# A change to a kernel

A Trainium2 kernel in raw Bass. Each change is traced through the code before it is run; then its result is given, and at the end why.

## The inputs

From the reference program:

~~~python
D_MODEL = 1024
BATCH = 1
SEQ = 256
DEPTH = 2
MEM_LEN = 256
HEAD_DIM = 64
ROPE_THETA = 10000.0
NORM_EPS = 1e-6
BLOCK = 128
SWA_HEADS = 8
SWA_KV_HEADS = 2
SWA_WINDOW = 128
MLA_HEADS = 8
MLA_Q_RANK = 384
MLA_KV_RANK = 256
MLA_NOPE_DIM = 64
MLA_ROPE_DIM = 32
MLA_V_DIM = 64
A_Q = SWA_HEADS * HEAD_DIM
A_KV = SWA_KV_HEADS * HEAD_DIM
EVEN_IN = A_Q + 2 * A_KV + MLA_Q_RANK + MLA_KV_RANK + MLA_ROPE_DIM
EVEN_SPLITS = [A_Q, A_Q + A_KV, A_Q + 2 * A_KV, A_Q + 2 * A_KV + MLA_Q_RANK,
               A_Q + 2 * A_KV + MLA_Q_RANK + MLA_KV_RANK]
EVEN_OUT = SWA_HEADS * HEAD_DIM + MLA_HEADS * MLA_V_DIM
DIL_HEADS = D_MODEL // HEAD_DIM
DIL_PATTERNS = ((128, 1), (512, 4), (2048, 16))
X_HEADS = 4
X_HEAD_DIM = 128
FFN_HIDDEN = -(-8 * D_MODEL // (3 * 256)) * 256
GRID_W = 64
CTX_LEN = 256
EPS = 1e-6
POOL_WINDOWS = (2, 4, 8, 16)
POOL_GROUPS = 4
POOL_GROUP_DIM = D_MODEL // 16
POOL_WIDTH = POOL_GROUPS * POOL_GROUP_DIM
SGU_CHUNK = 128
SGU_HEADS = 4
NA_KH = 8
def setup_inputs(seed=0):
    out = dict(first_inputs(seed))
    for name, value in second_inputs(seed + 1).items():
        if name != "x":
            out[name + "_2"] = value
    return out
def setup_inputs(seed=0):
    import zlib
    import numpy as np
    out = dict(_drawn_inputs(seed))
    spreads = {}
    factors = {'l0_mix_norm': 8.0,
     'l0_sinks': 7.463,
     'l0_q_norm': 8.0,
     'l0_kv_norm': 8.0,
     'l0_x_norm': 8.0,
     'l0_mem_norm': 8.0,
     'l0_ffn_norm': 6.231,
     'l1_mix_norm': 8.0,
     'l1_x_norm': 8.0,
     'l1_mem_norm': 8.0,
     'l1_ffn_norm': 6.571,
     'ctx_2': 21.48,
     'pool_scale_2': 2.708,
     'na_rpb_2': 7.528,
     'c_ctx_2': 8.0}
    for name, (base, spread) in spreads.items():
        noise = np.random.default_rng([zlib.crc32(name.encode()), seed]).standard_normal(out[name].shape)
        drawn = base * np.exp(spread * noise) if base else spread * noise
        out[name] = jnp.asarray(drawn.astype(out[name].dtype))
    for name, factor in factors.items():
        out[name] = (out[name] * factor).astype(out[name].dtype)
    return out
~~~

## The kernel

This version passes the check below. Parts that the changes do not touch are left out, as marked.

~~~python
from contextlib import ExitStack
import numpy as np
import concourse.bass as bass
from concourse import mybir
F32 = mybir.dt.float32
F32R = mybir.dt.float32r
I32 = mybir.dt.int32
ACT = mybir.ActivationFunctionType
ALU = mybir.AluOpType
AX = mybir.AxisListType
P = 128
D = 1024
KD = D // P
S = 256
NB = S // P
NEG = -1.0e30
# ... lines 17 to 20 left out
BANK = 512
SLOT = 2048
RING, PIECE, NFULL = 2 * SLOT, 1024, 8
NSPLIT = 2
# ... lines 25 to 31 stand in the diff
NCONST = _at
NFIRST = CONST_COLS["rot64"][0]
VEC_A = [("l0_mix_norm", 8), ("l0_x_norm", 8), ("l0_mem_norm", 8), ("l0_ffn_norm", 8),
# ... lines 35 to 41 left out
        at = base
# ... lines 43 to 47 left out
def constants():
    c = np.zeros((P, NCONST), np.float32)
    def put(name, a):
        lo, hi = CONST_COLS[name]
        c[:, lo:hi] = a
    put("ident", np.eye(P))
    put("ones", 1.0)
# ... lines 55 to 61 stand in the diff
    for j in range(16):
# ... lines 63 to 73 stand in the diff
    put("window", np.tile(np.where(inside, 0.0, NEG), (2, 4)))
    t = np.arange(S)
    inv = (np.float32(10000.0) ** (-np.arange(16, dtype=np.float32) / np.float32(16))).astype(np.float32)
    row_a = (t // 64).astype(np.float32)[:, None] * inv
    col_a = (t % 64).astype(np.float32)[:, None] * inv
# ... lines 79 to 87 stand in the diff
    put("freq_mla", f)
    spread = np.zeros((P, 4, P))
    for g in range(4):
        spread[32 * g, g] = 1.0
    put("spread", spread.reshape(P, 4 * P))
    return c
def masks():
# ... lines 95 to 98 left out
    n = np.zeros((S, S))
    for window, dil in ((128, 1), (512, 4), (2048, 16)):
        n += (d >= 0) & (d % dil == 0) & (d <= window // dil * dil)
    dil = np.where(n > 0, np.log(np.maximum(n, 1.0)), NEG)
    m = np.stack([causal, swa, dil]).reshape(3, NB, P, S).transpose(2, 0, 1, 3)
    return np.ascontiguousarray(m.reshape(P, 3 * BANK)).astype(np.float32)
def pool_matrices():
    t = np.arange(S)
    a = np.zeros((4, S, S))
    for g, w in enumerate((2, 4, 8, 16)):
        lo, hi = np.clip(t - w // 2, 0, S), np.clip(t + w - w // 2, 0, S)
# ... lines 110 to 113 left out
def build(nc, A, out):
    vcol = vec_columns()
    ctx = ExitStack()
    with ctx:
        def sb(name, shape, dt=F32):
            return ctx.enter_context(nc.sbuf_tensor(name, shape, dt))
        def sem(name):
            return ctx.enter_context(nc.semaphore(name))
# ... lines 122 to 124 left out
        RAW = sb("raw", [P, RING])
# ... lines 126 to 129 left out
        MASK = sb("mask", [P, 3 * BANK])
        CST = sb("cst", [P, NCONST])
        ROPE = sb("rope", [P, 4, S])
        SM = sb("scores", [P, 4, BANK])
        RSTD = sb("rstd", [P, 2 * S])
        PT = sb("probs_t", [P, 2, 2, BANK])
# ... lines 136 to 145 left out
        PST = ctx.enter_context(nc.psum_tensor("pst", [P, BANK], F32))
# ... lines 147 to 152 left out
        def const(name, rows=P):
            lo, hi = CONST_COLS[name]
            return CST[0:rows, lo:hi]
        ident, ones = const("ident"), const("ones")
        row_of_two = [bass.AP(tensor=ident.tensor, offset=ident.offset + e, ap=[[ident.ap[0][0], 2], [0, 64]])
                      for e in range(2)]
        def view(t, base, shape, p0=0, p1=P):
            n = 1
            for x in t.shape[1:]:
                n *= x
            dims, step = [], 1
            for k in reversed(shape):
                dims.insert(0, [step, k])
                step *= k
# ... lines 167 to 172 stand in the diff
            def __init__(self, high, low):
                self.high, self.low = high, low
            def tokens(self, lo, hi):
                return Pair(self.high[:, :, lo:hi], self.low[:, :, lo:hi])
            def tiles(self, lo, hi):
                return Pair(self.high[:, lo:hi, :], self.low[:, lo:hi, :])
# ... lines 179 to 188 left out
        def hr(base, tiles, T):
            return Pair(view(HR, base, (tiles, T)), view(HR, 4096 + base, (tiles, T)))
# ... lines 191 to 244 left out
        def part(src, base, n, at=0):
# ... lines 246 to 361 left out
        pieces, raw_at, landed, after, arrivals = {}, {}, {}, {}, []
# ... lines 363 to 383 left out
        def two_blocks(q, k, mask, v, dst, dv, h, sink=None, past=False):
            lo = 64 * (h % 2) if dv == 64 else 0
# ... lines 386 to 396 left out
        causal, swa, dil = (MASK[:, BANK * i:BANK * (i + 1)] for i in range(3))
# ... lines 398 to 431 left out
        def prob_slots(tasks):
            wide = [MASK[:, 0:BANK], MASK[:, BANK:2 * BANK]] if tasks[0]["nq"] == 1 else []
# ... lines 434 to 444 left out
        cols_full = sem("cols_full")
        cols_free = sem("cols_free")
# ... lines 447 to 452 stand in the diff
        sq_done = sem("sq_done")
        root_done = sem("root_done")
# ... lines 455 to 458 left out
        stored = sem("stored")
# ... lines 460 to 462 left out
        rot_done = sem("rot_done")
# ... lines 464 to 488 left out
        rotated = {}
# ... lines 490 to 495 left out
        def banks(m, T):
            per = BANK // T
            return [list(range(i, min(i + per, m))) for i in range(0, m, per)]
        def arrive(eng):
            eng.drain().then_inc(phase, 1)
        def join(eng, state):
            state["phase"] += 4
            eng.wait_ge(phase, state["phase"])
# ... lines 504 to 512 left out
        sin64, cos64, sin_mla, cos_mla = (table(lambda i: ROPE[:, i, :], i) for i in range(4))
        sin_axial, cos_axial = table(const, "sin_axial"), table(const, "cos_axial")
        swa_raw = [q_t(4, S)[:, 2 * i:2 * i + 2, :] for i in range(2)] + [swa_k]
        mla_raw = [mq[0:96, 2 * i:2 * i + 2, :] for i in range(4)] + [kr]
        dil_raw = [t(8, S)[:, 2 * i:2 * i + 2, :] for t in (q_t, k_t) for i in range(4)]
        na_raw = lambda T: [t(4, n)[:, 2 * i:2 * i + 2, 0:S] for t, n in ((q_t, T), (k_t, 2 * S)) for i in range(2)]
# ... lines 519 to 536 left out
        def _(pe):
# ... lines 538 to 554 left out
            def bank():
                g = st["acc"]
                st["acc"] += 1
                if g >= 4:
                    pe.wait_ge(acc_free[g % 4], g // 4)
                return PSACC[g % 4]
            def need(n):
                if n > waited[0]:
                    pe.wait_ge(stored, n)
# ... lines 564 to 571 left out
            def arriving(groups, ready):
                kt = len(groups[0][0][1])
                for k in range(kt):
                    need(ready(k))
                    for outs in groups:
# ... lines 577 to 581 left out
                        if k == kt - 1:
                            ins.then_inc(acc_full, 1)
# ... lines 584 to 586 left out
            def side_by_side(n, src, kt=KD, ready=None):
                for i in range(n):
                    wh, wl = grid(take(kt, 2 * P), kt, 2 * P)
                    tiles = ([bank(), bank()],) if ready is not None and i == 0 else ([None], [None])
                    for n_group, group in enumerate(tiles):
                        if group[0] is None:
                            group[0] = bank()
                        for k in range(kt):
# ... lines 595 to 598 left out
                            for j, b in enumerate(group):
# ... lines 600 to 605 left out
                                else:
                                    mm(b[:, 0:S], wl[:, k, c], high, start=False, stop=False)
                                    ins = mm(out, wh[:, k, c], two, start=False, stop=k == kt - 1)
                                    if k == kt - 1:
                                        ins.then_inc(acc_full, 1)
                    used()
            def groups_of(groups, ready):
                if ready is None:
                    for g in groups:
                        for dst, triples in g(bank()):
                            ins = product(dst, triples)
                        ins.then_inc(acc_full, 1)
                else:
                    arriving([g(bank()) for g in groups], ready)
            def turned(w, cols, src, kt, T, M=P, ready=None):
                wh, wl = w
                def group(m):
                    return lambda b: [
                        (b[0:M, T * j:T * j + T],
                         [((wh[:, k, cols[i]:cols[i] + M], wl[:, k, cols[i]:cols[i] + M]),
                           (src.high[:, k, 0:T], src.low[:, k, 0:T])) for k in range(kt)])
                        for j, i in enumerate(m)]
                groups_of([group(m) for m in banks(len(cols), T)], ready)
# ... lines 629 to 702 left out
            def mean_square(sq, nt, T, busy=0):
# ... lines 704 to 712 left out
                ins.then_inc(acc_full, 1)
            def spread(T, at=0, dst=PST, to=None, column=False):
                w, sel = T // 4, const("spread")
                to = at if to is None else to
                st["spread"] += 1
                pe.wait_ge(root_done, st["spread"])
# ... lines 719 to 721 left out
                if column:
                    for j in range(4):
                        lo = w * (j % 2)
# ... lines 725 to 730 left out
            def copied(g):
                pe.wait_ge(acc_free[g % 4], g // 4 + 1)
            def rotate(raw, rot, name, g):
                copied(g)
                for r in raw:
                    rotated.setdefault(name, []).append(st["acc"])
                    st["rope"] += 1
                    b = bank()
                    p0, n = r.start_partition(), r.shape[0]
                    for j in range(r.shape[1]):
                        ins = mm(b[p0:p0 + n, S * j:S * j + S], rot[p0:p0 + n, p0:p0 + n], r[:, j, :],
                                 start=True, stop=True)
                    ins.then_inc(acc_full, 1)
            def attention(tasks, mods=0, lead=None, tail=None, keys=None, ropes=None, late=None, busy={}):
# ... lines 745 to 768 left out
                def output(j):
# ... lines 770 to 774 left out
                    for n in range(kb):
                        for e in range(2):
                            t = tasks[2 * j + e]
                            lo, dv, c = t["at"]
                            v, at, w, to = t["sums"][n]
# ... lines 780 to 785 left out
                pe.wait_ge(rope_done, turned_by if ropes is None else ropes)
# ... lines 787 to 793 left out
                for j in range(pairs + 2):
# ... lines 795 to 797 left out
                    if j + 1 < pairs:
                        keep_busy(busy.get((j, "scores"), 0), PSO)
                        if j == 0:
                            copied(have - 1)
                            pe.wait_ge(rope_done, turned_by)
                        if j + 1 == late:
                            pe.wait_ge(rope_done, st["rope"])
# ... lines 805 to 824 left out
            def heads_product(stores):
# ... lines 826 to 836 left out
                def rest():
                    part(3, KD).then_inc(acc_full, 1)
# ... lines 839 to 861 left out
            def last_product(src, step):
# ... lines 863 to 880 left out
                ins.then_inc(acc_full, 1)
# ... lines 882 to 890 left out
            def turn_in(src):
                for j in range(4):
# ... lines 893 to 897 left out
                    ins.then_inc(acc_full, 1)
# ... lines 899 to 908 left out
            nc.tensor.transpose(b[:, 128:244], raw_vec[0:116, 1, :], ident[0:116, 0:116]).then_inc(acc_full, 1)
# ... lines 910 to 913 left out
            for l in range(2):
                ready = one_by_one() if l else by_tile(S)
                st["store"] += 4
                if l == 0:
# ... lines 918 to 932 left out
                    product(b[0:96, S:2 * S], [((wh[:, k, 64:160], wl[:, k, 64:160]),
                                                (AT[:, 0, k, 0:S], AT[:, 1, k, 0:S])) for k in range(KD)])\
                        .then_inc(acc_full, 1)
# ... lines 936 to 947 left out
                    ins.then_inc(acc_full, 1)
# ... lines 949 to 962 left out
                    def mla_lead():
# ... lines 964 to 967 left out
                        for t in range(NB):
                            c = slice(P * t, P * t + P)
                            b = bank()
                            product(b[:].rearrange("p (h d) -> p h d", h=8),
                                    [((ckvn.high[:, k, c], ckvn.low[:, k, c]), (heads(wh, k), heads(wl, k)))
                                     for k in range(2)]).then_inc(acc_full, 1)
                        used()
                    st["store"] += 1
                    attention(swa_tasks + mla_tasks, MODS, lead=mla_lead, tail=heads_product, late=SWA_H // 2,
                              keys=st["acc"] - 3, busy={(1, "scores"): 9, (2, "turn"): 7})
                else:
                    out = []
                    for i in range(10):
# ... lines 981 to 985 left out
                        if i == 0:
                            mean_square(sq1, KD, S)
# ... lines 988 to 994 stand in the diff
                side_by_side(3, ot)
                project(1, at_pair.tokens(S, 2 * S))
                mean_square(sq1, KD, S)
                project(1, at_pair.tokens(S, 2 * S))
                spread(S)
                values(1, blocks=(2, 3))
                project(2, at_pair, ready=by_tile(S))
                attention(x_tasks, lead=lambda: values(1, blocks=(2, 3)), keys=st["acc"] - 2, busy={(2, "turn"): 15})
# ... lines 1003 to 1020 left out
                        st["store"] += tiles // 2
# ... lines 1022 to 1032 left out
            for l in range(2):
                T = 2 * S if l == 0 else S
                blocks = list(range(T // P))
                if l == 0:
# ... lines 1037 to 1048 left out
                    ins.then_inc(acc_full, 1)
# ... lines 1050 to 1062 left out
                ins.then_inc(acc_full, 1)
# ... lines 1064 to 1071 left out
                for s in range(T // S):
# ... lines 1073 to 1079 left out
                    ins.then_inc(acc_full, 1)
                if l:
                    spread(S, at=S)
                for s in range(T // S):
                    g0 = st["acc"] - T // S
                    pe.wait_ge(acc_free[g0 % 4], g0 // 4 + 1)
# ... lines 1086 to 1088 left out
                    ins.then_inc(acc_full, 1)
                pe.wait_ge(ln_done, 4 if l == 0 else 6)
                for s in range(T // S):
# ... lines 1092 to 1100 left out
                    ins.then_inc(acc_full, 1)
                st["store"] += 2 * (T // S) + (4 if l else 0)
                for i in range(5):
                    if l and i == 2:
                        need(st["store"])
                    if i < 4:
                        project(1, at_pair, T if i < 2 else 2 * S)
# ... lines 1108 to 1121 stand in the diff
                pe.wait_ge(cols_free, st["pair"])
                for src, kt in ((pot(T), 2), (sot(T), 2), (ot_na(T), 4)):
                    for m in range(KD):
# ... lines 1125 to 1129 left out
                        else:
                            w = take(8, P)
                            turned(grid(w, 8, P), [0], at_pair, KD, T)
                        turned(grid(w, kt, P, base=8 * P), [0], src, kt, T)
# ... lines 1134 to 1149 left out
                pe.wait_ge(max_done, st["task"])
# ... lines 1151 to 1165 left out
                        st["store"] += tiles * T // BANK
# ... lines 1167 to 1181 left out
                                turn_out(m - 1, st["acc"] - 3)
                        if last:
                            turn_out(3, st["acc"] - 1)
# ... lines 1185 to 1191 stand in the diff
            def skew():
                pool.wait_ge(o_full, st["task"])
                nc.gpsimd.memset(lines, 0.0).then_inc(pad_zero, 1)
# ... lines 1195 to 1199 left out
                for i in range(16):
                    pool.wait_ge(w_low, split_pieces[ffn_split[0] + 2 * i - 1])
                    l, j = i // 8, i % 8
# ... lines 1203 to 1210 stand in the diff
            def attention(tasks, lead=None):
                slots, first = prob_slots(tasks), st["task"]
                for n, t in enumerate(tasks):
# ... lines 1214 to 1217 left out
                    nc.gpsimd.tensor_scalar(p, p, STAT[:, n % len(slots), 6:7], None, ALU.mult).then_inc(p_done, 1)
                st["task"] += len(tasks)
            def bias(l):
# ... lines 1221 to 1229 left out
                win = const("window")
                for i in range(NB * NA_H):
                    pool.wait_ge(w_low, split_pieces[bias_split[l] + i])
                    row = BIAS[:, i // NA_H, i % NA_H, :]
                    nc.gpsimd.tensor_tensor(row, row, win, ALU.add).then_inc(bias_done, 1)
            pool.wait_ge(sin_done, 1)
            rope(swa_raw, cos64, "swa")
# ... lines 1237 to 1243 stand in the diff
            for l in range(2):
                if l:
# ... lines 1246 to 1257 stand in the diff
                    (first_in, A["vec_a"], raw_vec[0:117, 0, :]), (first_in, A["vec_b"], raw_vec[0:116, 1, :]),
                    (first_in, A["consts"][:, P:NFIRST], CST[:, P:NFIRST]),
                    (const_in, bass.AP(tensor=A["positions"].tensor, offset=0, ap=[[0, P], [1, S]]),
# ... lines 1261 to 1263 left out
            def bank():
                g = st["acc"]
                st["acc"] += 1
                act.wait_ge(acc_full, g + 1)
                return PSACC[g % 4], acc_free[g % 4]
# ... lines 1269 to 1274 left out
            def split(n=1):
                for _ in range(n):
                    s = st["split"]
                    if s >= len(split_ids):
                        return
                    st["split"] += 1
                    u = split_ids[s]
                    if s >= NSPLIT:
                        act.wait_ge(*split_free[s - NSPLIT])
                    for n in range(len(pieces[u])):
                        split_piece(s, n)
            def copy_out(dst, src=lambda b: b[:, 0:BANK], scale=1.0):
                b, free = bank()
                nc.scalar.activation(dst, src(b), ACT.Copy, scale=scale).then_inc(free, 1)
            def second_halves(dst):
# ... lines 1290 to 1295 stand in the diff
            def squares(src, sq, nt, T, res=False):
                nc.scalar.activation(SCRATCH[:, st["roots"] % 11:st["roots"] % 11 + 1], EPSC[:], ACT.Sqrt)
                st["roots"] += 1
                for k in range(nt):
                    if res:
                        g = st["res"][k * len(st["res"]) // nt]
                        act.wait_ge(acc_free[g % 4], g // 4 + 1)
                    nc.scalar.activation(sq[:, k, 0:T], src[:, k, 0:T], ACT.Square).then_inc(sq_done, 1)
            def residual_squares(units, sq, T, gain=None):
                nc.scalar.activation(SCRATCH[:, st["roots"] % 11:st["roots"] % 11 + 1], EPSC[:], ACT.Sqrt)
                st["roots"] += 1
                n = 8
                for u in range(units):
                    if u < units - 1:
                        split()
                    for i in range(n * u // units, n * (u + 1) // units):
                        g = st["acc"] + i
                        act.wait_ge(acc_free[g % 4], g // 4 + 1)
# ... lines 1314 to 1317 left out
            def half_squares(s, g, k0):
                act.wait_ge(acc_free[g % 4], g // 4 + 1)
                for k in (k0, k0 + 1):
                    nc.scalar.activation(sq_half[s][:, k, :], XC[:, k, S * s:S * s + S], ACT.Square).then_inc(sq_done, 1)
            def gained_highs(units, gain, n=4):
                nc.scalar.activation(SCRATCH[:, st["roots"] % 11:st["roots"] % 11 + 1], EPSC[:], ACT.Sqrt)
                st["roots"] += 1
                for u in range(units):
                    if u < units - 1:
                        split()
                    for i in range(n * u // units, n * (u + 1) // units):
                        g = st["acc"] + i
                        act.wait_ge(acc_free[g % 4], g // 4 + 1)
# ... lines 1331 to 1372 left out
            def attention(tasks, mods=0, lead=None):
# ... lines 1374 to 1389 left out
                def probs(n):
# ... lines 1391 to 1396 left out
                    nc.scalar.activation(PT[:, j % 2, n % 2, 0:w], b[:, 0:w], ACT.Copy).then_inc(t_copied, 1)
# ... lines 1398 to 1455 left out
            for l in range(2):
# ... lines 1457 to 1512 left out
                else:
                    g = st["acc"]
# ... lines 1515 to 1526 stand in the diff
                        for t in range(NB):
                            ins = nc.scalar.activation(v_dil[:, t, S * i:S * i + S], b[:, S * t:S * t + S], ACT.Copy,
# ... lines 1529 to 1535 stand in the diff
                residual(1)
                split()
# ... lines 1538 to 1560 left out
                for kind, c in ffn_turns:
                    tiles = FFN_CHUNKS[c][1]
                    if kind == "in":
                        for m in range(0, tiles, 2):
# ... lines 1565 to 1573 left out
                            act.wait_ge(stored, st["store"] - 1)
# ... lines 1575 to 1604 left out
            for l in range(2):
# ... lines 1606 to 1630 left out
                for s in range(T // S):
                    g = st["acc"]
                    st["acc"] += 1
                    highs([pot(T).tokens(S * s, S * s + S)], ready=(acc_free[g % 4], g // 4 + 1))
                if l:
                    shifted_highs(1, 0, S, mem_chunks()[0:2], 1, 0)
                for s in range(T // S):
                    g = st["acc"]
                    st["acc"] += 1
                    highs([sot(T).tokens(S * s, S * s + S)], ready=(acc_free[g % 4], g // 4 + 1))
                if l:
                    shifted_highs(1, 0, S, mem_chunks()[2:4], 1, 4)
                for i in range(2):
# ... lines 1644 to 1660 stand in the diff
                    for m in range(KD):
                        b, free = bank()
                        i = st["sig"]
                        if b3 or m >= 2:
                            g = st["acc"] - 1 - 3
                            act.wait_ge(acc_free[g % 4], g // 4 + 1)
# ... lines 1667 to 1678 left out
                for kind, c in ffn2_turns(T):
                    if kind == "in":
                        for m in range(0, tiles, 2):
# ... lines 1682 to 1687 left out
                            for n in banks(2, T) if l == 0 else ():
                                b, free = bank()
                                g, i = st["acc"] - 1, st["sig"]
                                if m or c or n[0]:
                                    act.wait_ge(stored, st["store"])
# ... lines 1693 to 1697 left out
                    else:
                        if l and (kind, c) == ffn2_turns(T)[-1]:
# ... lines 1700 to 1712 left out
                            for j in range(2):
# ... lines 1714 to 1716 left out
                                act.dma_start(out[0, P:2 * P, BANK * j:BANK * j + BANK], y).then_inc(out_sem, 16)
# ... lines 1718 to 1745 left out
                                split()
            act.wait_ge(out_sem, 32)
            assert st["split"] == len(split_ids)
# ... lines 1749 to 1755 stand in the diff
            BIG = 3.0e38
            def link(ins):
                st["chain"] += 1
                ins.then_inc(chain["dve"], 1)
                dve.wait_ge(chain["dve"], st["chain"])
            def bank():
                g = st["acc"]
                st["acc"] += 1
                dve.wait_ge(acc_full, g + 1)
                return PSACC[g % 4], acc_free[g % 4]
            def own(free):
                dve.wait_ge(free, (st["acc"] - 1) // 4 + 1)
            def split_piece(s, n):
# ... lines 1769 to 1772 left out
                r, c = raw_at[u, n], slice(w0, w0 + nw)
# ... lines 1774 to 1776 left out
            def split(n=1):
                for _ in range(n):
                    s = st["split"]
                    if s >= len(split_ids):
                        return
                    st["split"] += 1
                    for n in range(len(pieces[split_ids[s]])):
                        split_piece(s, n)
            def tmp_like(i, d):
                return view(PT, BANK * (2 + i % 2), tuple(d.shape[1:]))
            def low():
# ... lines 1788 to 1796 left out
                ins.then_inc(stored, 1)
            def room():
# ... lines 1799 to 1802 left out
                if i >= 2:
                    dve.wait_ge(stored, i - 1)
# ... lines 1805 to 1808 left out
            def inverted(T, at=0):
                g = st["acc"]
                st["acc"] += 1
                dve.wait_ge(acc_free[g % 4], g // 4 + 1)
                w = T // 4
                V.reciprocal(RSTD[:, at:at + w], RSTD[:, at:at + w]).then_inc(root_done, 1)
            def spreaded():
                st["spread"] += 1
                dve.wait_ge(spread_done, st["spread"])
# ... lines 1818 to 1884 left out
            def gained_low(m, gain):
                for k in m:
                    st["store"] += 1
                    dve.wait_ge(high_done, st["store"])
                    V.scalar_tensor_tensor(at_pair.low[:, k, 0:S], XC[:, k, 0:S], VEC[:, gain + k:gain + k + 1],
                                           at_pair.high[:, k, 0:S].bitcast(F32), ALU.mult, ALU.subtract)\
                        .then_inc(stored, 1)
# ... lines 1892 to 1896 left out
            def times_row(dst, g, scale=1.0):
                dve.wait_ge(acc_full, g + 1)
                V.scalar_tensor_tensor(dst, PSACC[g % 4][:].rearrange("p (a n) -> p a n", a=2), scale, RROW2, ALU.mult,
                                       ALU.mult).then_inc(acc_free[g % 4], 1)
# ... lines 1901 to 1911 left out
            def merged_low(T, k):
# ... lines 1913 to 1915 left out
                V.tensor_tensor(d.low[:, k, 0:T], y_t(T)[:, k, :], d.high[:, k, 0:T].bitcast(F32), ALU.subtract)\
                    .then_inc(stored, 1)
            def modulation(upto):
                while st["mod"] < upto:
# ... lines 1920 to 1926 left out
                    V.tensor_reduce(new, parts, AX.X, ALU.add).then_inc(cols_free, 1)
# ... lines 1928 to 1931 left out
            def late_op():
# ... lines 1933 to 1941 left out
                else:
                    dve.wait_ge(mod_added, st["added"] - vectors(q) + 1)
# ... lines 1944 to 1947 left out
            def late_known(upto):
                while st["known"] < upto:
# ... lines 1950 to 1953 left out
                    for s in range(vectors(q)):
                        cols = PSS[1][:, S * s:S * s + S].rearrange("p (c j r) -> p j c r", c=2, r=32)[:, :, :, 0]
                        ins = V.tensor_tensor(MODC[:, m:m + KD, s].rearrange("p (j c) -> p j c", c=2), cols,
                                              VEC[:, bm:bm + KD].rearrange("p (j c) -> p j c", c=2), ALU.add)
                    ins.then_inc(mod_known, 1)
                    dve.wait_ge(mod_known, q + 1)
            def turned(ins):
                st["turned"] += 1
                ins.then_inc(rope_done, 1)
                dve.wait_ge(rope_done, st["turned"])
            def key_turned():
                b, free = bank()
                V.tensor_tensor(kr_turned[:, 0, :], b[64:96, 0:S], sin_mla(kr)[:, 0, :], ALU.mult).then_inc(free, 1)
                st["rot"] += 1
                own(free)
            def key_spread():
# ... lines 1970 to 1975 stand in the diff
                    b, free = bank()
                    p0, n = r.start_partition(), r.shape[0]
                    m = r.shape[1]
                    rot = b[p0:p0 + n, 0:S * m].rearrange("p (a n) -> p a n", a=m)
                    tmp = TMP[p0:p0 + n, 0, 0:S * m].rearrange("p (a n) -> p a n", a=m)
                    V.tensor_tensor(tmp, rot, sinv(r), ALU.mult).then_inc(free, 1)
                    st["rot"] += 1
                    dve.wait_ge(rot_done, st["rot"])
                    own(free)
                    turned(V.tensor_tensor(r, r, tmp, ALU.add))
            def final_tiles(u):
# ... lines 1987 to 1989 left out
                for t in (1, 0):
                    if t == 0:
                        dve.wait_ge(fin_sq, 2 * u + 1)
                    c = slice(S * u, S * u + S)
                    V.tensor_tensor(out_nat[:, t, c], OUT_T[t][u // 2][:, S * (u % 2):S * (u % 2) + S], out_gain[:, c],
                                    ALU.mult).then_inc(fin_y, 1)
            def first_halves(dst):
                for j in range(2):
                    b, free = bank()
                    st["relu"] += 1
                    dve.wait_ge(relu_done, st["relu"])
                    half = dst[:, S * j:S * j + S]
                    V.tensor_tensor(half, half, b[:, 0:S], ALU.add).then_inc(free, 1)
# ... lines 2003 to 2039 left out
            def attention(tasks, mods=0, lead=None, both=False, between=()):
# ... lines 2041 to 2066 left out
                def inverse(n):
# ... lines 2068 to 2075 left out
                    if both:
                        p = slots[n % len(slots)][:, 0:S]
                        V.tensor_scalar(p, p, stat[:, 6:7], None, ALU.mult).then_inc(p_done, 1)
                    p, c = slots[n % len(slots)][:, S:2 * S], 5 + t["nq"]
                    V.tensor_scalar(p, p, stat[:, c:c + 1], None, ALU.mult).then_inc(p_done_dve, 1)
                def output(n):
                    d = tasks[n]["dst"]
                    if d is not None:
                        dve.wait_ge(high_done, st["store"] + 1)
                        st["store"] += 1
                        V.tensor_tensor(d.low[:, 0, :], out_bank(first, lots[n])[:, 0:S],
                                        d.high[:, 0, :].bitcast(F32), ALU.subtract).then_inc(stored, 1)
# ... lines 2088 to 2116 left out
            def angle(i):
# ... lines 2118 to 2121 left out
                ang = ROPE[:, i, :]
# ... lines 2123 to 2134 left out
            for k in range(KD):
                g = st["acc"] + k // 2
                dve.wait_ge(acc_free[g % 4], g // 4 + 1)
                V.tensor_tensor(sq_x[:, k, :], XC[:, k, 0:S], XC[:, k, 0:S], ALU.mult).then_inc(sq_done, 1)
            st["acc"] += 5
            for l in range(2):
                if l == 0:
# ... lines 2142 to 2178 left out
                    attention(swa_tasks + mla_tasks, MODS,
                              lead=lambda: rope(mla_raw[0:4], sin_mla),
                              between=(key_turned, key_spread))
                    st["acc"] += 2
                else:
# ... lines 2184 to 2190 left out
                    times_row(dil_raw[0], g, 64 ** -0.5)
                    for i in range(1, 10):
                        if i < 8:
                            times_row(dil_raw[i], st["acc"], 64 ** -0.5 if i < 4 else 1.0)
# ... lines 2195 to 2201 stand in the diff
                    st["acc"] += 2
                for m in banks(8, S):
                    if m[0]:
# ... lines 2205 to 2215 left out
                for m in banks(8, S):
# ... lines 2217 to 2223 left out
                for kind, c in ffn_turns:
                    tiles = FFN_CHUNKS[c][1]
                    if kind == "in":
                        for m in range(0, tiles, 2):
# ... lines 2228 to 2235 left out
                            V.tensor_tensor(gate, gate, RROW2, ALU.mult).then_inc(gate_scaled, 1)
# ... lines 2237 to 2243 left out
                            V.tensor_tensor(up, raw_gate, up, ALU.mult).then_inc(val_done, 1)
# ... lines 2245 to 2248 left out
                    else:
# ... lines 2250 to 2256 left out
                        raw = l == 0 and (kind, c) == ffn_turns[-1]
# ... lines 2258 to 2274 left out
            for l in range(2):
# ... lines 2276 to 2283 left out
                else:
# ... lines 2285 to 2288 left out
                    dve.wait_ge(acc_free[g % 4], g // 4 + 1)
# ... lines 2290 to 2295 left out
                for b in range(nb):
                    V.tensor_scalar(vs[:, b, :], vs[:, b, :], BN[:, b, 6:7], BN[:, b, 8:9], ALU.subtract,
                                    ALU.mult).then_inc(ln_done, 1)
# ... lines 2299 to 2312 left out
                for s in range(T // S):
# ... lines 2314 to 2317 left out
                    V.tensor_scalar(t[:, 1, :], b[:, S:2 * S], VEC[:, ps + 1:ps + 2], None, ALU.mult).then_inc(free, 1)
# ... lines 2319 to 2322 left out
                for s in range(T // S):
                    b, free = bank()
                    i = room()
                    c = slice(S * s, S * s + S)
                    V.tensor_tensor(TMP[:, i % 2, :].rearrange("p (a n) -> p a n", a=2),
                                    b[:, 0:BANK].rearrange("p (a n) -> p a n", a=2),
                                    u_t(T)[:, :, c], ALU.mult).then_inc(free, 1)
# ... lines 2330 to 2333 left out
                for i in range(5):
                    if i < 4:
# ... lines 2336 to 2342 stand in the diff
                mod_gain(l, 1)
                for b3 in range(3):
                    for m in range(KD):
                        g = st["acc"]
                        st["acc"] += 1
                        dve.wait_ge(acc_free[g % 4], g // 4 + 1)
# ... lines 2349 to 2352 left out
                        tmp = TMP[:, m % 2, 0:T]
# ... lines 2354 to 2357 left out
                        V.tensor_tensor(tmp if b3 else y, SM[:, i % 2, 0:T], b[:, 0:T], ALU.mult).then_inc(free, 1)
# ... lines 2359 to 2381 left out
                for kind, c in ffn2_turns(T):
                    if kind == "in":
                        for m in range(0, tiles, 2):
# ... lines 2385 to 2393 left out
                            for n in banks(2, T) if l == 0 else ():
                                b, free = bank()
                                st["relu"] += 1
                                dve.wait_ge(relu_done, st["relu"])
# ... lines 2398 to 2445 left out
            V.tensor_reduce(RCOL, STAT[:, 0:2, 0:4], AX.X, ALU.add).then_inc(fin_root, 1)
# ... lines 2447 to 2449 left out
            for j in range(2):
# ... lines 2451 to 2453 left out
                V.tensor_scalar(y, y, RCOL[:, 0:1], None, ALU.mult).then_inc(fin_half, 1)
            assert st["split"] == len(split_ids)
        @block.sync
        def _(sp):
            def rows(name):
                return A[name][0].rearrange("(b p) d -> p b d", p=P)
            def small_tables(l):
# ... lines 2461 to 2463 left out
                for g in range(4):
                    lo = 64 * (g % 2)
                    sp.dma_start(wpool[lo:lo + 64, g // 2, lo:lo + 64], A["w_pool_2"][l, g]).then_inc(b2_in, 16)
# ... lines 2467 to 2520 left out
~~~

## The check

Each version is built for the chip and then run in the instruction-level simulator with its race detector on. The run must end, and the outputs must be finite and agree with the reference within bounds. A version can fail by a data race, a semaphore race, a deadlock, NaN or inf, wrong values, a read of memory that it has not written, or a refusal by the build. The simulator fills memory that was never written with NaN and refuses most reads of bytes that still belong to an earlier tile.

## Change 1, to the kernel above

~~~diff
--- before.py
+++ after.py
@@ -25,7 +25,7 @@
 CONST_COLS = {}
 _at = 0
 for _name, _width in (("ident", 128), ("ones", 128), ("spread", 512), ("rot64", 128), ("rot_mla", 128),
-                      ("rot_axial", 128), ("window", 256), ("cos_axial", 256), ("sin_axial", 256), ("freq64", 1),
+                      ("window", 256), ("cos_axial", 256), ("sin_axial", 256), ("freq64", 1),
                       ("freq_mla", 1)):
     CONST_COLS[_name] = (_at, _at + _width)
     _at += _width
@@ -55,7 +55,7 @@
     rot64 = np.zeros((P, P))
     for h in range(2):
         for j in range(32):
-            rot64[h * 64 + j, h * 64 + 32 + j] = -1.0
+            rot64[h * 64 + j, h * 64 + 32 + j] = 1.0
             rot64[h * 64 + 32 + j, h * 64 + j] = 1.0
     put("rot64", rot64.T)
     rot_mla = np.zeros((P, P))
@@ -63,11 +63,6 @@
         rot_mla[64 + j, 80 + j] = -1.0
         rot_mla[80 + j, 64 + j] = 1.0
     put("rot_mla", rot_mla.T)
-    rot_axial = np.zeros((P, P))
-    for j in range(64):
-        rot_axial[2 * j, 2 * j + 1] = -1.0
-        rot_axial[2 * j + 1, 2 * j] = 1.0
-    put("rot_axial", rot_axial.T)
     col = np.arange(64)
     start = np.clip(col - 8, 0, 48)
     inside = (col[None, :] >= start[:, None]) & (col[None, :] < start[:, None] + 16)
@@ -79,9 +74,9 @@
     ang = np.concatenate([row_a, col_a], axis=1).T
     ang = np.tile(np.repeat(ang, 2, axis=0), (2, 1))
     put("cos_axial", np.cos(ang))
-    put("sin_axial", np.sin(ang))
+    put("sin_axial", np.sin(ang) * np.tile([-1.0, 1.0], P // 2)[:, None])
     inv32 = (np.float32(10000.0) ** (-np.arange(0, 64, 2, dtype=np.float32) / np.float32(64))).astype(np.float32)
-    put("freq64", np.tile(inv32, 4)[:, None])
+    put("freq64", np.concatenate([-inv32, inv32, -inv32, inv32])[:, None])
     inv16 = (np.float32(10000.0) ** (-np.arange(0, 32, 2, dtype=np.float32) / np.float32(32))).astype(np.float32)
     f = np.zeros((P, 1))
     f[64:96, 0] = np.tile(inv16, 2)
@@ -167,6 +162,7 @@
             assert base + step <= n
             return bass.AP(tensor=t[:].tensor, offset=p0 * n + base, ap=[[n, p1 - p0]] + dims)
         TMP = view(PT, 2 * BANK, (2, BANK))
+        OTHER = [view(PT, BANK * i, (2, S)) for i in range(2)]
         def wk(base, *shape, **kw):
             return view(WK, base, shape, **kw)
         class Pair:
@@ -447,6 +443,7 @@
         acc_full = sem("acc_full")
         acc_free = [sem(f"acc_free{i}") for i in range(4)]
         rope_done = sem("rope_done")
+        exchanged = sem("exchanged")
         bias_done = sem("bias_done")
         phase = sem("phase")
         chain = {e: sem("chain_" + e) for e in ("act", "dve", "pool")}
@@ -988,7 +985,7 @@
                         elif i == 1:
                             spread(S, column=True)
                         else:
-                            rotate(dil_raw[i - 2:i - 1], const("rot64"), "dil", out[i - 2])
+                            st["rope"] += 1
                     values(1)
                     attention(dil_tasks, MODS, lead=lambda: values(1), tail=heads_product, busy={(1, "scores"): 5, (1, "second"): 6})
                 pe.wait_ge(cols_free, st["pair"])
@@ -1108,14 +1105,13 @@
                     else:
                         values(1, blocks=[0, 1, 2, 3])
                     if i:
-                        rotate(na_raw(T)[i - 1:i], const("rot_axial"), f"na{l}",
-                               st["acc"] - 1 - (len(banks(2, T)) if i < 2 else 2))
+                        st["rope"] += 1
                 gates = []
                 def gate_tail(stores):
                     gates.append(take(8, P))
                     turned(grid(gates[0], 8, P), [0], at_pair, KD, T)
                 attention(na_tasks(l), 0 if l else MODS, lead=lambda: values(1, blocks=[0, 1, 2, 3]), tail=gate_tail,
-                          keys=st["acc"] - 3, ropes=st["rope"] - 1)
+                          keys=st["acc"] - 2, ropes=st["rope"] - 1)
                 if l == 0:
                     bias_split.append(st["split"] + 1)
                 need(st["store"] - (8 if l == 0 else 4))
@@ -1185,7 +1181,7 @@
             assert st["unit"] == len(order)
         @block.gpsimd
         def _(pool):
-            st = {"phase": 0, "rot": 0, "task": 0, "acc": 0}
+            st = {"phase": 0, "rot": 0, "task": 0, "acc": 0, "swaps": 0}
             go = lambda: fence(pool, st)
             nc.gpsimd.memset(EPSC[:], EPS).then_inc(pad_zero, 1)
             nc.gpsimd.memset(SILC[:], 0.0).then_inc(pad_zero, 1)
@@ -1203,8 +1199,12 @@
                     src = bass.AP(tensor=WK[:].tensor, offset=127 * l, ap=[[6400, 120], [0, 8], [1, 127]])
                     pool.dma_start(SKEW[l][:, 8 * j:8 * j + 8, :], src).then_inc(skew_w, 16)
             def rope(raw, cosv, name):
-                for g, r in zip(rotated[name], raw):
-                    pool.wait_ge(acc_full, g + 1)
+                for g, r in zip(rotated[name] if name else raw, raw):
+                    if name:
+                        pool.wait_ge(acc_full, g + 1)
+                    else:
+                        st["swaps"] += 1
+                        pool.wait_ge(exchanged, 64 * st["swaps"])
                     nc.gpsimd.tensor_tensor(r, r, cosv(r), ALU.mult).then_inc(rot_done, 1)
                     st["rot"] += 1
                     pool.wait_ge(rot_done, st["rot"])
@@ -1237,7 +1237,7 @@
             attention(swa_tasks + mla_tasks, lead=lambda: rope(mla_raw, cos_mla, "mla"))
             st["task"] += X_H
             skew()
-            rope(dil_raw, cos64, "dil")
+            rope(dil_raw, cos64, None)
             attention(dil_tasks)
             st["task"] += X_H
             pool.wait_ge(o_full, st["task"])
@@ -1246,12 +1246,12 @@
                     pool.wait_ge(max_done, st["task"])
                 nc.gpsimd.memset(wpool, 0.0).then_inc(pad_zero, 1)
                 bias(l)
-                rope(na_raw(2 * S if l == 0 else S), cos_axial, f"na{l}")
+                rope(na_raw(2 * S if l == 0 else S), cos_axial, None)
                 attention(na_tasks(l))
         @block.scalar
         def _(act):
             st = {"phase": 0, "chain": 0, "acc": 0, "task": 0, "sig": 0, "split": 0, "store": 0, "res": [], "lot": 0,
-                  "pair": 0, "roots": 0, "steps": 0}
+                  "pair": 0, "roots": 0, "swaps": 0, "steps": 0}
             go = lambda: fence(act, st)
             for done, src, dst in (
                     (ident_in, A["consts"][:, 0:P], CST[:, 0:P]),
@@ -1290,6 +1290,18 @@
                 for j in range(2):
                     b, free = bank()
                     nc.scalar.activation(dst[:, S * j:S * j + S], b[:, S:2 * S], ACT.Copy).then_inc(relu_done, 1)
+            def exchange(raw, g, blocks):
+                n = st["swaps"]
+                st["swaps"] += 1
+                act.wait_ge(acc_free[g % 4], g // 4 + 1)
+                if n > 1:
+                    act.wait_ge(rope_done, 8 + n - 1)
+                dst = OTHER[n % 2]
+                for lo in range(4):
+                    to = slice(32 * lo, 32 * lo + 32) if blocks else slice(64 * (lo // 2) + lo % 2, 64 * (lo // 2) + 64, 2)
+                    at = 32 * (lo ^ 1) if blocks else 64 * (lo // 2) + (lo % 2 ^ 1)
+                    of = slice(at, at + 32) if blocks else slice(at, 64 * (lo // 2) + 64, 2)
+                    act.dma_start(dst[to], raw[of]).then_inc(exchanged, 16)
             def residual(n):
                 st["res"] = list(range(st["acc"], st["acc"] + n))
                 st["acc"] += n
@@ -1515,12 +1527,18 @@
                     st["acc"] += 1
                     split()
                     root(KD, S)
-                    split(3)
+                    split()
+                    exchange(dil_raw[0], g, True)
+                    for i in range(1, 3):
+                        split()
+                        exchange(dil_raw[i], g + 1 + i, True)
                     for i in range(4):
                         highs(mem_chunks()[i:i + 1])
                         split()
-                    split()
-                    st["acc"] += 13
+                        exchange(dil_raw[3 + i], g + 4 + i, True)
+                    split()
+                    exchange(dil_raw[7], g + 8, True)
+                    st["acc"] += 7
                     act.wait_ge(acc_free[g % 4], g // 4 + 1)
                     def v_lead(i):
                         b, free = bank()
@@ -1529,7 +1547,6 @@
                                                        scale=RCOL[:, t:t + 1])
                         ins.then_inc(free, 1)
                         split()
-                        st["acc"] += i < 2
                     for i in range(3):
                         v_lead(i)
                     attention(dil_tasks, MODS, lead=lambda: v_lead(3))
@@ -1644,17 +1661,16 @@
                     for m in banks(2, T):
                         copy_out(q_t(4, T)[:, 2 * i + m[0]:2 * i + m[-1] + 1, :], shape(len(m)), 64 ** -0.5)
                     split()
-                    st["acc"] += i
+                    exchange(na_raw(T)[i], st["acc"] - 1, False)
                 for i in range(2):
                     for m in range(2):
                         copy_out(k_t(4, 2 * S)[:, 2 * i + m, :])
                     split()
-                    st["acc"] += 1
+                    exchange(na_raw(T)[2 + i], st["acc"] - 1, False)
                 def na_lead(i):
                     for j in range(2):
                         copy_out(v_na[:, 2 * j:2 * j + 2, S * i:S * i + S], shape2)
                     split()
-                    st["acc"] += i == 0
                 na_lead(0)
                 attention(na_tasks(l), 0 if l else MODS, lead=lambda: na_lead(1))
                 for b3 in range(3):
@@ -1749,7 +1765,7 @@
         @block.vector
         def _(dve):
             st = {"phase": 0, "chain": 0, "acc": 0, "task": 0, "rot": 0, "sig": 0, "split": 0, "store": 0, "mod": 0,
-                  "relu": 0, "turned": 0, "spread": 0, "added": 0, "known": 0}
+                  "relu": 0, "turned": 0, "spread": 0, "added": 0, "known": 0, "swaps": 0}
             go = lambda: fence(dve, st)
             V = nc.vector
             pending = []
@@ -1970,6 +1986,16 @@
                 rep = lambda a: bass.AP(tensor=a.tensor, offset=a.offset, ap=[list(a.ap[0]), [0, MLA_H], [1, S]])
                 dve.wait_ge(rot_done, st["rot"])
                 turned(V.tensor_tensor(mk[64:96, :, :], rep(kr), rep(kr_turned[:, 0, :]), ALU.add))
+            def rope_exchanged(r, sinv):
+                n = st["swaps"]
+                st["swaps"] += 1
+                dve.wait_ge(stored, st["store"])
+                tmp = TMP[:, 0, :].rearrange("p (a n) -> p a n", a=2)
+                dve.wait_ge(exchanged, 64 * (n + 1))
+                link(V.tensor_tensor(tmp, OTHER[n % 2], sinv(r), ALU.mult))
+                st["rot"] += 1
+                dve.wait_ge(rot_done, st["rot"])
+                turned(V.tensor_tensor(r, r, tmp, ALU.add))
             def rope(raw, sinv):
                 dve.wait_ge(stored, st["store"])
                 for i, r in enumerate(raw):
@@ -2195,7 +2221,7 @@
                         st["acc"] += 1
                         split()
                         if i > 1:
-                            rope(dil_raw[i - 2:i - 1], sin64)
+                            rope_exchanged(dil_raw[i - 2], sin64)
                         if 2 <= i < 6:
                             memory(1, i - 2, i - 1)
                     attention(dil_tasks, MODS)
@@ -2336,7 +2362,7 @@
                         split()
                     st["acc"] += len(banks(2, T)) if i < 2 else 2
                     if i:
-                        rope(na_raw(T)[i - 1:i], sin_axial)
+                        rope_exchanged(na_raw(T)[i - 1], sin_axial)
                 st["acc"] += 2
                 dve.wait_ge(bias_done, NB * NA_H * (l + 1))
                 attention(na_tasks(l), 0 if l else MODS)
~~~

### Trace

1. The diff, in order.
 - `CONST_COLS` loses `rot_axial` (128 columns). `rot64` gets +1 in both halves. `sin_axial` takes alternating signs, and `freq64` is negative on rows 0-31 and 64-95.
 - `OTHER` is new: two (2, S) views of PT at elements 0 and 512. Semaphore `exchanged` is new.
 - PE: the dilated and axial `rotate` calls become `st["rope"] += 1`. `keys` changes from `-3` to `-2`.
 - Pool: `rope` with name None waits `exchanged` at `64 * st["swaps"]`.
 - ACT: `exchange` issues four DMAs from `raw` to `OTHER[n % 2]`. Bank counts change.
 - DVE: `rope_exchanged` reads OTHER and writes `TMP` and `r`.

2. Signs. The rotation needs out[j] = -x[j+32] and out[j+32] = x[j]. `rot64` is now a plain swap, and rows 0-31 of the sine table come from a negative frequency, so the minus moves into the sine. Cosine is even. `swa` still uses `rot64` with `sin64`, so it keeps the same product. For the axial table, row 2j gets -1 and row 2j+1 gets +1, matching the removed `rot_axial`. The body of `angle` is mostly left out, so its reduction of negative angles cannot be checked. The printed algebra agrees.

3. Constant columns. `NCONST` falls by 128. `NFIRST` is the start of `rot64`, which lies before the removed entry. No printed use of `rot_axial` remains.

4. Exchange indices. Blocks: lo=0 writes partitions 0-31 from 32-63, lo=1 writes 32-63 from 0-31, and lo=3 writes 96-127 from 64-95. Axial: lo=0 writes 0,2,..,62 from 1,3,..,63, and lo=3 writes 65,..,127 from 64,..,126. Each DMA covers 32 partitions and the four cover all 128. The partition step of two sits in dim 0, where the Trainium skill's DMA page says the DGE takes the partition. Both sides are F32 SBUF, so no cast is asked of an ACT-issued DMA.

5. Bank counts, dilated layer, base g. On PE: product 0 at g, mean square at g+1, products 1 to 7 at g+2 to g+8, then values. ACT waits on g for raw 0, g+1+i for raws 1 and 2 (g+2, g+3), g+4+i for raws 3 to 6 (g+4 to g+7), and g+8 for raw 7. The old `+= 13` was 7 products plus 6 rotations, so 7 remains. The two later rotations were the removed `i < 2` increments. ACT splits number 1+3+4+1 = 9 before and 1+1+2+4+1 = 9 after. The axial ACT code drops one bank for each removed rotation. With values taking two banks, old `acc-3` and new `acc-2` name the same values bank.

6. `rope_done` base. Before layer 1, `turned` runs 3 times for `swa_raw`, 4 times for `mla_raw[0:4]` and once in `key_spread`: 8. Swap n reuses the slot of n-2. Its wait `8 + n - 1` means swaps 0 to n-2 have been added: n=2 waits 9, n=7 waits 14, n=15 waits 22. A slot is therefore overwritten only after DVE has read it.

7. Could that wait deadlock? Exchange 2 waits 9, which needs swap 0: DVE after `times_row(dil_raw[2])`, with Pool after `exchanged >= 64`. Exchange 0 was issued earlier, and ACT's highs that `memory(1, 0, 1)` may need follow exchange 2, while `memory` itself follows swap 0 on DVE. No cycle appears. On the axial side exchange 10 waits 17, hence swap 8, hence Pool's `bias`. DVE has made two of its splits before that swap, and ACT has made three before blocking. No cycle in the printed lines.

8. PT against attention. OTHER covers the bytes of PT[:, 0, 0] and PT[:, 0, 1]. DVE runs the last `rope_exchanged` before its `attention`, including the probability scaling, and `turned` waits for completion. PE waits `rope_done` for all swaps before the second pair's scores. TMP starts at 2*BANK, apart from OTHER. The printed order holds.

9. Does the wait on `exchanged` identify one exchange? Each exchange issues `act.dma_start(dst[to], raw[of]).then_inc(exchanged, 16)` four times, giving 64. Pool waits `64 * st["swaps"]` and DVE waits `64 * (n + 1)`. The guard is `if n > 1`, so exchange 1 waits only for `acc_free` of bank g+2. That is released by `times_row(dil_raw[1], ...)`, which DVE runs at i=1, while swap 0 is consumed at i=2. ACT can issue all of exchange 1 with exchange 0 outstanding and nothing yet past the wait for 64.

10. Does the shared queue close this? Eight DMAs may be in flight, able to raise 128, against a wait for 64. The Trainium skill's page on DMA says completion is not FIFO per issuing engine, and that two DMAs in flight on one semaphore can let a wait pass before the earlier has landed. Three DMAs of exchange 0 and one of exchange 1 also make 64, as do partial increments. Pool would then scale `dil_raw[0]` while a DMA still reads it, and DVE would read an unfilled part of OTHER[0].

11. Later trips. Exchange 2 waits 9, so swap 0 is done but swap 1 may not be: exchanges 1 and 2 overlap around the wait for 128. Exchange 7 waits 14, so exchanges 6 and 7 overlap around 448. For the axial pair, exchange 9 waits 16, met by swap 7, while exchange 8 may still be in flight around 576. The `8 + n - 1` wait protects slot reuse only and allows two exchanges on one counter throughout.

12. Weighing. Signs, indices, bank counts and slot reuse close on printed lines. What stays open is that increments from exchange n+1 can meet the wait meant for exchange n, first at 64. The order is absent on every schedule, so a detector of semaphore races should meet it at the first dilated swap. The data hazards of step 10 follow from it. The forecast is a semaphore race on `exchanged`.

Verdict before the run: it fails with a semaphore race (chance of passing: 17 in 100).

### Result

The version failed with a semaphore race.

~~~text
SemaphoreRace: Pool (I-13458) waits for semaphore $129 exchanged >= 64, which can be met by Activation (I-14539) (incremented it to 16), Activation (I-14540) (incremented it to 32), Activation (I-14541) (incremented it to 48), Activation (I-14542) (incremented it to 64) and also by Activation (I-14549) (incremented it to 80), Activation (I-14550) (incremented it to 96), Activation (I-14551) (incremented it to 112), Activation (I-14552) (incremented it to 128): on hardware the wait may pass after either.
~~~

## Trying a fix

Steps 9 to 11 found this fault. Pool I-13458 is the first wait for 64; Activation I-14539 to I-14542 are exchange 0, and I-14549 to I-14552, raising `exchanged` to 128, are exchange 1. Separate counters for the two `OTHER` slots cure Pool's wait, DVE's wait and the axial calls together.

~~~diff
--- before.py
+++ after.py
@@ -444,5 +444,5 @@
         acc_free = [sem(f"acc_free{i}") for i in range(4)]
         rope_done = sem("rope_done")
-        exchanged = sem("exchanged")
+        exchanged = [sem(f"exchanged{i}") for i in range(2)]
         bias_done = sem("bias_done")
         phase = sem("phase")
@@ -1204,6 +1204,7 @@
                         pool.wait_ge(acc_full, g + 1)
                     else:
+                        n = st["swaps"]
                         st["swaps"] += 1
-                        pool.wait_ge(exchanged, 64 * st["swaps"])
+                        pool.wait_ge(exchanged[n % 2], 64 * (n // 2 + 1))
                     nc.gpsimd.tensor_tensor(r, r, cosv(r), ALU.mult).then_inc(rot_done, 1)
                     st["rot"] += 1
@@ -1302,5 +1303,5 @@
                     at = 32 * (lo ^ 1) if blocks else 64 * (lo // 2) + (lo % 2 ^ 1)
                     of = slice(at, at + 32) if blocks else slice(at, 64 * (lo // 2) + 64, 2)
-                    act.dma_start(dst[to], raw[of]).then_inc(exchanged, 16)
+                    act.dma_start(dst[to], raw[of]).then_inc(exchanged[n % 2], 16)
             def residual(n):
                 st["res"] = list(range(st["acc"], st["acc"] + n))
@@ -1992,5 +1993,5 @@
                 dve.wait_ge(stored, st["store"])
                 tmp = TMP[:, 0, :].rearrange("p (a n) -> p a n", a=2)
-                dve.wait_ge(exchanged, 64 * (n + 1))
+                dve.wait_ge(exchanged[n % 2], 64 * (n // 2 + 1))
                 link(V.tensor_tensor(tmp, OTHER[n % 2], sinv(r), ALU.mult))
                 st["rot"] += 1
~~~

Exchange n+2 is the next on its counter, and its `rope_done` wait needs swap n added, hence both consumer waits passed. Swaps 0, 1 and 2 wait for 64, 64 and 128, each with exactly the DMAs of its own slot counted. One more semaphore is used and no ordering wait is added, so no new cycle arises. The risk is a hidden fault in left-out code, chiefly the negative angles in `angle` or another use of PT. Chance of passing: 80 in 100.

The patched version passed the check.

The run confirms that the count race is gone and that no hidden fault showed; the patched version was not run on a chip. The patch cures the fault: each `OTHER` slot has its own count, and exchange n+2 is held by `rope_done` until swap n is added. It costs one semaphore and keeps two exchanges in flight. The hunks were tested only together, and no further fault shows in the printed lines.

## Why change 1 failed

The deciding rule is on the Trainium skill's DMA page: with two DMAs in flight on one semaphore, the later one's increments can fill the count awaited for the earlier one. Before the change PE rotated into a PSUM bank and Pool waited on `acc_full`, so these swaps had no DMA count to share.

A chip could be harmed: the page reports stale data on trn2 from such sharing. Here Pool could scale `dil_raw[0]` while a DMA still reads it, or DVE could read an unfilled `OTHER[0]`; not run.

The trace in hindsight. The forecast was right, by the real cause. Step 9 decided it, finding exchange 1 held only by its bank, and step 10 supplied the completion rule; both hold. The patched version lacks the data hazards of step 10. It keeps the signs, indices, bank counts and slot waits, so its pass settles for the simulator the open negative angles of step 2, the stepped partitions of step 4 and the deadlock doubt of step 7. Steps 2, 7 and 8 rested partly on left-out lines: `angle`, `memory` and `turned_by`.

To carry over. When DMAs awaited at different points count on one semaphore, check that each later DMA is ordered after the earlier wait, or after all the increments which that wait counts; if it is ordered after neither, the counts race. A guard on slot reuse that still lets the next slot's DMAs start early does not separate the counts.
